# A change to a kernel

A Trainium2 kernel in Tile for eight cores. Each change is traced through the code before it is run; then its result is given, and at the end why.

## The inputs

From the reference program:

~~~python
D_MODEL = 1024
BATCH = 1
SEQ = 1024
DEPTH = 2
CHUNK = 64
Q_BLOCK = 128
HEAD_DIM = 64
ROPE_THETA = 10000.0
EPS = 1e-6
N_HEADS_TOTAL = D_MODEL // HEAD_DIM
SB_HEADS = N_HEADS_TOTAL // 4
SB_WIDTH = SB_HEADS * HEAD_DIM
SW_HEADS = N_HEADS_TOTAL // 2
SW_KV_HEADS = SW_HEADS // 4
SW_WINDOW = 128
SW_WINDOW_CHUNKS = SW_WINDOW // CHUNK
SW_WIDTH = SW_HEADS * HEAD_DIM
ML_HEADS = N_HEADS_TOTAL // 4
ML_NOPE = HEAD_DIM
ML_ROPE = HEAD_DIM // 2
ML_V = HEAD_DIM
ML_Q_RANK = D_MODEL // 4
ML_KV_RANK = D_MODEL // 8
ML_WIDTH = ML_HEADS * ML_V
MIX_WIDTH = SB_WIDTH + SW_WIDTH + ML_WIDTH
D_FF = 4 * D_MODEL
IN_SB = 3 * SB_WIDTH
IN_SW = SW_WIDTH + 2 * SW_KV_HEADS * HEAD_DIM
IN_ML = ML_Q_RANK + ML_KV_RANK + ML_ROPE
IN_WIDTH = IN_SB + IN_SW + IN_ML
kernel_name = "hybrid_stickbreak_swa_mla_block"
_drawn_inputs = setup_float32
def setup_float32(seed: int = 0) -> dict:
    key = jax.random.key(0)
    ks = jax.random.split(key, 16)
    def nrm(k, shape, scale):
        return jax.random.normal(k, shape, jnp.float32) * scale
    def gain(k, shape):
        return 1.0 + 0.02 * jax.random.normal(k, shape, jnp.float32)
    return {
        "x": nrm(ks[0], (BATCH, SEQ, D_MODEL), 1.0),
        "attn_norm": gain(ks[1], (DEPTH, D_MODEL)),
        "w_in": nrm(ks[2], (DEPTH, D_MODEL, IN_WIDTH), D_MODEL ** -0.5),
        "mla_q_norm": gain(ks[3], (DEPTH, ML_Q_RANK)),
        "mla_kv_norm": gain(ks[4], (DEPTH, ML_KV_RANK)),
        "w_mla_uq": nrm(ks[5], (DEPTH, ML_Q_RANK, ML_HEADS * (ML_NOPE + ML_ROPE)), ML_Q_RANK ** -0.5),
        "w_mla_ukv": nrm(ks[6], (DEPTH, ML_KV_RANK, ML_HEADS * (ML_NOPE + ML_V)), ML_KV_RANK ** -0.5),
        "sink_logits": nrm(ks[7], (DEPTH, SW_HEADS), 0.5),
        "group_norm": gain(ks[8], (DEPTH, MIX_WIDTH)),
        "w_out": nrm(ks[9], (DEPTH, MIX_WIDTH, D_MODEL), MIX_WIDTH ** -0.5),
        "mlp_norm": gain(ks[10], (DEPTH, D_MODEL)),
        "w_mlp_in": nrm(ks[11], (DEPTH, D_MODEL, D_FF), D_MODEL ** -0.5),
        "w_mlp_out": nrm(ks[12], (DEPTH, D_FF, D_MODEL), D_FF ** -0.5),
        "final_norm": gain(ks[13], (D_MODEL,)),
    }
def setup_float32(seed=0):
    import zlib
    import numpy as np
    out = dict(_drawn_inputs(seed))
    spreads = {}
    factors = {'mla_q_norm': 8.0,
     'mla_kv_norm': 4.655,
     'sink_logits': 8.0,
     'group_norm': 3.171,
     'mlp_norm': 3.036,
     'final_norm': 2.711}
    for name, (base, spread) in spreads.items():
        noise = np.random.default_rng([zlib.crc32(name.encode()), seed]).standard_normal(out[name].shape)
        drawn = base * np.exp(spread * noise) if base else spread * noise
        out[name] = __import__('jax').numpy.asarray(drawn.astype(out[name].dtype))
    for name, factor in factors.items():
        out[name] = (out[name] * factor).astype(out[name].dtype)
    return out
def setup_inputs():
    return {k: jnp.asarray(v).astype(jnp.bfloat16) for k, v in setup_float32(0).items()}
~~~

## The kernel

This version passes the check below. Parts that the changes do not touch are left out, as marked.

~~~python
import numpy as np
import ml_dtypes
import concourse.bass as bass
from concourse import mybir
BF = mybir.dt.bfloat16
F32 = mybir.dt.float32
HF = mybir.dt.float16
AF = mybir.ActivationFunctionType
OP = mybir.AluOpType
AX = mybir.AxisListType
EPS = 1e-6
ALL = ("core_a", "core_b", "hbm")
GROUPS = [list(range(8))]
NEG = -30000.0
L = 2
def input_shard_spec():
    return {
        "x": (None, ALL, None),
        "sink_logits": (None, ALL),
        "w_mlp_in": (None, None, ALL),
        "w_mlp_out": (None, ALL, None),
    }
def _const_tables():
    i = np.arange(128)
    ident = np.eye(128)
    negtri = np.where(i[:, None] >= i[None, :], -8.0, 0.0)
    def perm(n):
        p = np.zeros((n, n))
        h = n // 2
        for d in range(h):
            p[d + h, d] = -1.0
            p[d, d + h] = 1.0
        return p
    perm128 = np.zeros((128, 128))
    perm128[:64, :64] = perm(64)
    perm128[64:, 64:] = perm(64)
    permml = np.zeros((128, 128))
    permml[64:96, 64:96] = perm(32)
    common = np.concatenate([ident, negtri, perm128, permml], axis=1)
    half = []
    for h in range(2):
# ... lines 42 to 53 stand in the diff
        ang = pos[None, :] * inv[:, None]
        return np.cos(ang).astype(np.float32), np.sin(ang).astype(np.float32)
    c, s = tab(64)
    csw, ssw = np.tile(c, (4, 1)), np.tile(s, (4, 1))
    c, s = tab(32)
    cml = np.concatenate([np.ones((64, 1024)), c, c, np.zeros((32, 1024))])
# ... lines 60 to 72 stand in the diff
        def __init__(self, eng):
            self.eng = eng
        def __getattr__(self, name):
            fn = getattr(self.eng, name)
            def call(*a, **k):
                i = fn(*a, **k)
                if pinned[0]:
                    tc.keep_in_program_order(i)
                return i
            return call
    V, S, T, G, GP = Ordered(nc.vector), Ordered(nc.scalar), Ordered(nc.tensor), nc.gpsimd, Ordered(nc.gpsimd)
    with tc.sbuf_pool(name="const", bufs=1) as cp, tc.sbuf_pool(name="wts", bufs=1) as wp, \
            tc.sbuf_pool(name="act", bufs=1) as ap, tc.sbuf_pool(name="tmp", bufs=1) as tp, tc.sbuf_pool(name="tmp2", bufs=2) as tp2, \
            tc.psum_pool(name="ps", bufs=1) as pp:
        def warm(n, to):
            for _ in range(n):
                T.matmul(to, ident, common[:, 0:2, :], start=True, stop=True, skip_group_check=True)
        def bank(b, shape=(128, 512), dt=F32, name="bank"):
            return pp.tile(list(shape), dt, tag=f"b{b}", name=name)
        x_tok = ap.tile([128, 1024], BF, tag="o_sw", name="x_tok")
        nc.sync.dma_start(out=x_tok[:], in_=ins["x"][0])
        common = cp.tile([128, 4, 128], HF, name="common")
        nc.sync.dma_start(out=common[:], in_=common_d[:, :].rearrange("p (a b) -> p a b", b=128))
        ident, negtri, perm128, permml = (common[:, j, :] for j in range(4))
        flat = cp.tile([128, 7, 128], HF, name="flat")
        for j, v in enumerate((-8.0, 1.0, 1 / 128, 1 / 256, 1 / 512, 1 / 1024, -NEG / 8)):
            nc.vector.memset(flat[:, j, :], v)
        negones, ones, o128, o256, o512, o1024, big = (flat[:, j, :] for j in range(7))
        exp_set = [S.preload_act_table_set("natural_log_exp_and_others")]
        identb = cp.tile([128, 128], BF, name="identb")
        nc.vector.tensor_copy(identb[:], ident)
        gst = cp.tile([64, 128], BF, name="gst")
        nc.vector.memset(gst[:], 0.0)
        sink1 = cp.tile([1, 2], BF, name="sink1")
        with tc.issue_after(exp_set[0].ins):
            gsa = cp.tile([16, 128], BF, name="gsa")
            nc.scalar.dma_start(out=gsa[:], in_=ins["attn_norm"].rearrange("l (k p) -> (l k) p", p=128))
            for r0, nm, pat in ((48, "mla_q_norm", "l (k p) -> (l k) p"), (52, "mla_kv_norm", "l (k p) -> (l k) p"),
                                (16, "mlp_norm", "l (k p) -> (l k) p"), (32, "group_norm", "l (k p) -> (l k) p"), (56, "final_norm", "(k p) -> k p")):
                src = ins[nm].rearrange(pat, p=128)
                nc.scalar.dma_start(out=gst[r0:r0 + src.shape[0], :], in_=src)
            nc.scalar.dma_start(out=sink1[:], in_=ins["sink_logits"].rearrange("l o -> o l"))
        r_vsw = cp.tile([128, 8, 128], HF, name="r_vsw")
        vwin = cp.tile([128, 8, 128], HF, name="vwin")
        r_vml = cp.tile([128, 8, 128], HF, name="r_vml")
        r_sb = cp.tile([128, 8, 192], HF, name="r_sb")
        r_sw = cp.tile([128, 8, 256], HF, name="r_sw")
        r_ml = cp.tile([128, 8, 128], HF, name="r_ml")
        r_mlq = cp.tile([128, 8, 64], HF, name="r_mlq")
        onesb = cp.tile([128, 128], BF, name="onesb")
# ... lines 123 to 142 stand in the diff
            tc.add_manual_dep(a.ins, b.ins.name, NS, reason="order")
        def act_exp(*a, **k):
            i = S.activation(*a, **k)
            after(i, exp_set[0])
            return i
        SY = mybir.DependencyInfo(mybir.DependencyClass.Sync, mybir.DependencyReason.DATA)
        def load(out, in_, src=None):
            d = nc.sync.dma_start(out=out, in_=in_)
            if src is not None:
                tc.add_manual_dep(d.ins, src.ins.name, SY, reason="prefetch order")
        def alloc_in():
            l = len(Wml)
            Wml.append(wp.tile([128, 8, 416], BF, tag="wml", name=f"wml{l}"))
            Wsb.append(wp.tile([128, 8, 768], BF, tag="wsb", name=f"wsb{l}"))
            Wsw.append(wp.tile([128, 8, 768], BF, tag="wsw", name=f"wsw{l}"))
            Wuq.append(wp.tile([128, 2, 384], BF, tag="wuq", name=f"wuq{l}"))
            Wukv.append(wp.tile([128, 512], BF, tag="wukv", name=f"wukv{l}"))
        def chunks_in(l):
            wv = ins["w_in"][l].rearrange("(k p) n -> p k n", p=128)
            out = []
            for k0 in (0, 4):
                out.append([(Wml[l][:, k0:k0 + 4, :], wv[:, k0:k0 + 4, 1536:1952])])
            out.append([(Wuq[l][:], ins["w_mla_uq"][l].rearrange("(k p) n -> p k n", p=128)), (Wukv[l][:], ins["w_mla_ukv"][l])])
            for t, lo in ((Wsb[l], 0), (Wsw[l], 768)):
                for k0 in (0, 4):
                    out.append([(t[:, k0:k0 + 4, :], wv[:, k0:k0 + 4, lo:lo + 768])])
            return out
        def chunks_out(l):
            Wo.append(wp.tile([128, 8, 1024], BF, tag="wo", name=f"wo{l}"))
            W1.append(wp.tile([128, 8, 512], BF, tag="w1", name=f"w1{l}"))
            W2.append(wp.tile([128, 4, 1024], BF, tag="w2", name=f"w2{l}"))
            out = []
            for t, nm, kc, ks in ((Wo, "w_out", 8, 2), (W1, "w_mlp_in", 8, 4), (W2, "w_mlp_out", 4, 2)):
                wv = ins[nm][l].rearrange("(k p) n -> p k n", p=128)
                for k0 in range(0, kc, ks):
                    out.append([(t[l][:, k0:k0 + ks, :], wv[:, k0:k0 + ks, :])])
# ... lines 179 to 192 left out
        gains = cp.tile([128, 64], F32, name="gains")
        gO = cp.tile([64, L, 16], F32, name="gO")
        def load_gains0():
            gps = bank(0, (128, 16), F32, "gpsa")
            T.matmul(gps[:], gsa[:], ident[0:16, 0:16], start=True, stop=True)
            V.tensor_copy(gains[:, 0:16], gps[:])
        def load_gains():
            gps = bank(0, (128, 64), F32, "gps")
            T.matmul(gps[:], gst[:], ident[0:64, 0:64], start=True, stop=True)
# ... lines 202 to 204 left out
        sinkb = cp.tile([128, 2], F32, name="sinkb")
        sink8 = cp.tile([128, 2], F32, name="sink8")
        def load_sinks():
# ... lines 208 to 210 left out
            V.tensor_scalar(sink8[:], sps[:], 8.0, None, OP.mult)
        def fold_w1(l, ks):
            for k in ks:
                tc.keep_in_program_order(nc.vector.tensor_scalar(W1[l][:, k, :], W1[l][:, k, :], gains[:, 16 + 8 * l + k:17 + 8 * l + k], None, OP.mult))
        def rsqrt_eps(out, ms):
            n = int(np.prod(out.shape[1:]))
            lg = tp.tile([128, 256], F32, tag="lg", name="lg")
# ... lines 218 to 222 left out
        def a2a(pairs, stream, pattern="R p S f -> S p R f", rep=None):
# ... lines 224 to 232 left out
        def scaled(src, col, n, name):
            t = tp2.tile([128, 8, n], F32, tag="xgn", name=name)
            V.tensor_tensor(t[:], src, gains[:, col:col + 8].unsqueeze(2).to_broadcast([128, 8, n]), OP.mult)
            return t
        def joint_rstd(ps, b, name):
            c, n = PIECES[ps[0]][0], sum(PIECES[p][1] for p in ps)
            sq = tp2.tile([128, 8, n], BF, tag=f"sqp{n}", name="sqp_" + name)
            for p in ps:
                o = PIECES[p][0] - c
                S.activation(sq[:, :, o:o + PIECES[p][1]], X[p][:], AF.Square)
# ... lines 243 to 249 left out
        def norm_sq(p, col):
            n = PIECES[p][1]
            sq = tp2.tile([128, 8, n], BF, tag="sqp32", name="sqp")
            S.activation(sq[:], X[p][:], AF.Square)
            xs = scaled(X[p][:], col, n, "xs")
            return [xs, sq, n, None]
        def norm_ms(st):
            _, sq, n, _ = st
            ms = st[3] = bank(5, (128, 256), F32, "msn")
            for k in range(8):
                T.matmul(ms[:, 0:n], o1024, sq[:, k, :], start=(k == 0), stop=(k == 7))
        def norm_out(st, dst):
            xs, _, n, ms = st
# ... lines 263 to 265 left out
            V.tensor_tensor(dst, xs[:], rs[:, 1, :].unsqueeze(1).to_broadcast([128, 8, n]), OP.mult)
        class Proj:
            def __init__(self, l):
                self.l = l
                self.st = {}
                self.hT = ap.tile([128, 8, 128], HF, tag="hT", name="hT")
                self.h = [(0, 64, self.hT[:, :, 0:64]), (64, 64, self.hT[:, :, 64:128]), (0, 128, self.hT[:])]
                self.s_ml = ap.tile([96, 8, 128], HF, tag="s_ml", name="s_ml")
                self.s_mlq = ap.tile([96, 8, 64], HF, tag="s_mlq", name="s_mlq")
                self.s_vml = ap.tile([128, 8, 64], HF, tag="s_vml", name="s_vml")
                self.s_sb = ap.tile([64, 8, 192], HF, tag="s_sb", name="s_sb")
                self.s_vsb = ap.tile([128, 8, 64], HF, tag="s_vsb", name="s_vsb")
                self.s_sw = ap.tile([64, 8, 256], HF, tag="s_sw", name="s_sw")
                self.s_vsw = ap.tile([128, 8, 64], HF, tag="s_vsw", name="s_vsw")
                self.swq = self.sbv = None
                self.wa = tp.tile([128, 5, 128], HF, tag="wa", name="wa")
                self.wb = tp.tile([128, 5, 128], HF, tag="wb", name="wb")
                self.lat = self.sbp = self.sbk = None
            def norm(self, ps):
# ... lines 285 to 287 left out
                for p, x in zip(ps, xs):
                    o, pn = PIECES[p][0] - c, PIECES[p][1]
                    V.tensor_tensor(hT[:, :, o:o + pn], x[:], r[:, o:o + pn].unsqueeze(1).to_broadcast([128, 8, pn]), OP.mult)
            def norm_sq(self, p):
                st = norm_sq(p, 8 * self.l)
                self.st[p] = st
            def norm_ms(self, p):
                norm_ms(self.st[p])
            def norm_out(self, p):
                c, n, hT = self.h[p // 2]
                o, pn = PIECES[p][0] - c, PIECES[p][1]
                norm_out(self.st[p], hT[:, :, o:o + pn])
# ... lines 300 to 342 left out
            def latents(self):
                l, lat = self.l, self.lat
                self.sql = sql = tp.tile([128, 3, 128], BF, tag="sql", name="sql")
                S.activation(sql[:], lat[:, 0:3, :], AF.Square)
                self.kra = kra = tp.tile([96, 2, 128], HF, tag="kra", name="kra")
                V.tensor_tensor(kra[64:96, 0, :], lat[64:96, 3, :], rope[64:96, 2, :], OP.mult)
                V.tensor_tensor(kra[64:96, 1, :], lat[64:96, 3, :], rope[64:96, 3, :], OP.mult)
# ... lines 350 to 356 left out
            def lat_norm(self):
                self.lr = tp.tile([128, 2, 128], F32, tag="lr", name="lr")
                rsqrt_eps(self.lr[:], self.lms[:, 0:2, :])
            def lat_out(self):
                l, lat = self.l, self.lat
                self.cT = cT = tp.tile([128, 3, 128], HF, tag="cT", name="cT")
                for m, gc, li in ((0, 48 + 2 * l, 0), (1, 49 + 2 * l, 0), (2, 52 + l, 1)):
                    V.scalar_tensor_tensor(cT[:, m, :], lat[:, m, :], gains[:, gc:gc + 1], self.lr[:, li, :], OP.mult, OP.mult)
            def evac_sb(self):
                sbp = self.sbp
                sview = self.s_sb[:].rearrange("p (t q h) f -> p t q h f", t=2, q=2)
                for par in range(2):
                    r0 = 64 * par
                    S.copy(sview[:, :, par, :, 128:192], sbp[r0:r0 + 64].rearrange("p t (h f) -> p t h f", h=2))
# ... lines 371 to 373 left out
            def sb_v(self):
                vv = self.s_vsb[:].rearrange("p (j h) f -> p j h f", h=2)
                S.copy(vv[:, :, 0, :], self.sbv[:].rearrange("p (j f) -> p j f", f=64))
                V.tensor_copy(vv[:, :, 1, :], vv[:, :, 0, :])
            def send_sb(self):
                a2a([(r_sb[0:64], self.s_sb[:])], "sb")
            def send_v(self):
                r_vsb = ap.tile([128, 8, 64], HF, tag="r_vsb", name="r_vsb")
                a2a([(r_vsw[:, :, 0:64], self.s_vsw[:]), (r_vsb[:], self.s_vsb[:]), (r_vml[:, :, 0:64], self.s_vml[:])], "v")
                return r_vsb
            def up(self):
# ... lines 385 to 395 left out
                T.matmul(krp[64:96], ident[64:96, 64:96], self.kra[64:96, 0, :], start=True, stop=False)
                T.matmul(krp[64:96], permml[64:96, 64:96], self.kra[64:96, 1, :], start=False, stop=True)
                self.qml, self.kml, self.vml, self.krp = qml, kml, vml, krp
            def sw_rope_q(self, i):
                c, n, _ = self.h[i]
                for dst, ti in ((self.wa, 0), (self.wb, 1)):
                    V.tensor_tensor(dst[:, 0:4, c:c + n], self.swq[:, :, c:c + n], rope[:, ti:ti + 1, c:c + n].to_broadcast([128, 4, n]), OP.mult)
            def sw_rope_k(self):
                for dst, ti in ((self.wa, 0), (self.wb, 1)):
                    V.tensor_tensor(dst[:, 4, :], self.swkv[:, 0, :], rope[:, ti, :], OP.mult)
            def sw_rot(self):
# ... lines 407 to 410 left out
                T.matmul(qrot[:], ident, wa[:, 0:4, :], start=True, stop=False)
                T.matmul(qrot[:], perm128, wb[:, 0:4, :], start=False, stop=True)
                T.matmul(krot, ident, wa[:, 4, :], start=True, stop=False)
                T.matmul(krot, perm128, wb[:, 4, :], start=False, stop=True)
                gv = s_sw[:].rearrange("p (g i) f -> p g i f", g=2)
                S.copy(wview[:, :, 0, 0:128], qrot[0:64])
                for g in range(2):
                    V.tensor_copy(gv[:, g, 0, 128:256], krot[64 * g:64 * g + 64])
                S.copy(wview[:, :, 1, 0:128], qrot[64:128])
                V.tensor_copy(gv[:, :, 1:4, 128:256], gv[:, :, 0:1, 128:256].to_broadcast([64, 2, 3, 128]))
            def sw_v(self):
                gv = self.s_vsw[:].rearrange("p (g i) f -> p g i f", g=2)
                S.copy(gv[:, :, 0, :], self.swkv[:, 1, :].rearrange("p (g f) -> p g f", g=2))
                V.tensor_copy(gv[:, :, 1:4, :], gv[:, :, 0:1, :].to_broadcast([128, 2, 3, 64]))
            def send_sw(self):
                a2a([(r_sw[0:64], self.s_sw[:])], "sw")
            def ml_rope(self):
                qml = self.qml
                self.qa = qa = tp.tile([96, 4, 128], HF, tag="qa", name="qa")
                self.qb = qb = tp.tile([96, 4, 128], HF, tag="qb", name="qb")
                V.tensor_tensor(qb[64:96], qml[64:96], rope[64:96, 3:4, :].to_broadcast([32, 4, 128]), OP.mult)
                V.tensor_tensor(qa[:], qml[0:96], rope[0:96, 2:3, :].to_broadcast([96, 4, 128]), OP.mult)
            def ml_k(self):
                s_ml = self.s_ml
                mview = s_ml[:].rearrange("p (j h) f -> p j h f", h=2)
                S.copy(s_ml[64:96, 0, 0:128], self.krp[64:96])
                S.copy(mview[0:64, :, 0, 0:128], self.kml[0:64])
            def ml_v(self):
                vv = self.s_vml[:].rearrange("p (j h) f -> p j h f", h=2)
                S.copy(vv[:, :, 0, :], self.vml.rearrange("p (j f) -> p j f", f=64))
# ... lines 441 to 446 left out
            def ml_rot(self):
                qrp = bank(6 if self.l else 7, (128, 4, 128), F32, "qrp")
                T.matmul(qrp[0:96], ident[0:96, 0:96], self.qa[:], start=True, stop=False)
                T.matmul(qrp[0:96], permml[64:96, 0:96], self.qb[64:96], start=False, stop=True)
                S.copy(self.s_mlq[:].rearrange("p (j h) f -> p j h f", h=2), qrp[0:96].rearrange("p j (h f) -> p j h f", h=2))
            def send_ml(self):
                a2a([(r_ml[0:96], self.s_ml[:]), (r_mlq[0:96], self.s_mlq[:])], "ml")
        def table(name, behind):
            pre = S.preload_act_table_set(name)
            for i in behind:
                after(pre, i)
            return pre
        pinned[0] = True
        xps = bank(2, (128, 8, 128), BF, "xps")
        for k in range(8):
            T.transpose(xps[:, k, :], x_tok[:, 128 * k:128 * k + 128], identb[:])
        X = []
        for p, (c, n) in enumerate(PIECES):
            X.append(ap.tile([128, 8, n], F32, tag=f"x{p}", name=f"x{p}"))
# ... lines 466 to 469 left out
        warm(8, pr.lat[:, 0:2, :])
        pr.norm((0, 1))
        warm(3, pr.lat[:, 0:2, :])
# ... lines 473 to 483 left out
        for l in range(L):
            if l == 0:
# ... lines 486 to 491 left out
                warm(4, bank(0, name="pre")[:, 0:256].rearrange("p (a b) -> p a b", b=128))
# ... lines 493 to 514 left out
            rO = ap.tile([64, 16, 128], HF, tag="rO", name="rO")
            offs = [(0, 0), (1, 0), (2, 0), (3, 0), (4, 0), (3, 320), (2, 384), (1, 448)]
            zb, zv = {}, {}
            def sb_scores(kbs):
                for kb in kbs:
                    b_, o_ = offs[kb]
                    if b_ not in zb:
                        zb[b_] = bank(b_, name=f"z{b_}")
                    zv[kb] = z = zb[b_][:, o_:o_ + 64 * (8 - kb)]
                    T.matmul(z.rearrange("p (r f) -> p r f", f=64), r_sb[:, kb, 0:128], r_sb[:, kb:8, 128:192], start=(kb < 5), stop=False, skip_group_check=True)
                    T.matmul(z[:, 0:64], ident, sbmask, start=False, stop=True, skip_group_check=True)
            spw = ap.tile([128, 2, 8, 512], HF, tag="ys", name="spw")
            sp, wt = spw[:, 0], spw[:, 1]
            def softplus(kbs):
                for kb in kbs:
                    n = 64 * (8 - kb)
                    i = S.activation(sp[:, kb, 512 - n:512], zv[kb], AF.Softplus, scale=0.125)
                    after(i, spt)
                    sps_i.append(i)
            sps_i = []
            smx = [tp.tile([128, 2, 4], F32, tag=f"smx{i}", name="smx") for i in range(2)]
            swd = [tp.tile([128, 2, 4, 128], BF, tag=f"swd{i}", name="swd") for i in range(2)]
            ptw = [tp.tile([128, 4, 128], HF, tag=f"ptw{i}", name="ptw") for i in range(2)]
            o_sw = ap.tile([64, 8, 128], HF, tag="o_sw", name="o_sw")
            swb = [None, None]
            smb = [tp.tile([128, 2, 4], BF, tag=f"smb{i}", name="smb") for i in range(2)]
            def diag(out, m, eng=V):
                eng.tensor_tensor(out, identb[:].unsqueeze(1).to_broadcast([128, 4, 128]), m.unsqueeze(2).to_broadcast([128, 4, 128]), OP.mult)
            def sw_scores(i):
                swb[i] = bank(6 + i, (128, 4, 128), F32, f"sw{i}")
                for r in range(4 * i, 4 * i + 4):
                    sc = swb[i][:, r % 4, :]
                    T.matmul(sc[64:128, :], r_sw[:, r, 64:128], r_sw[:, r, 128:256], start=True, stop=True, skip_group_check=True)
                    T.matmul(sc[0:64, 0:64], r_sw[:, r, 0:64], r_sw[:, r, 128:192], start=True, stop=True, skip_group_check=True)
                    if r > 0:
                        T.matmul(sc[0:64, 64:128], r_sw[:, r, 0:64], r_sw[:, r - 1, 192:256], start=True, stop=True, skip_group_check=True)
                    else:
                        T.matmul(sc[0:64, 64:128], negones[0:1, 0:64], big[0:1, 0:64], start=True, stop=True, skip_group_check=True)
            def sw_max(i):
                V.reduce_max(smx[i][:, 0], swb[i][:], axis=AX.X)
                V.tensor_scalar(smb[i][:, 0], smx[i][:, 0], sink8[:, l:l + 1], None, OP.max)
                diag(swd[i][:, 0], smb[i][:, 0])
            def sw_sink(i):
                act_exp(smb[i][:, 1], smb[i][:, 0], AF.Exp, bias=sinkb[:, l:l + 1], scale=-0.125)
                diag(swd[i][:, 1], smb[i][:, 1], GP)
            def sw_exp(i):
                st = bank(6 + i, (128, 4, 128), F32, f"swt{i}")
                T.matmul(st[:], negb[:], swd[i][:, 0], start=True, stop=False, skip_group_check=True)
                for r in range(4 * i, 4 * i + 4):
                    sc = st[:, r % 4, :]
                    T.matmul(sc[0:64, :], r_sw[:, r, 128:192], r_sw[:, r, 0:128], start=False, stop=True, skip_group_check=True)
                    T.matmul(sc[64:128, 64:128], r_sw[:, r, 192:256], r_sw[:, r, 64:128], start=False, stop=True, skip_group_check=True)
                    if r > 0:
                        T.matmul(sc[64:128, 0:64], r_sw[:, r - 1, 192:256], r_sw[:, r, 0:64], start=False, stop=True, skip_group_check=True)
                    else:
                        T.matmul(sc[64:128, 0:64], negones[0:1, 0:64], big[0:1, 0:64], start=False, stop=True, skip_group_check=True)
                return act_exp(ptw[i][:], st[:], AF.Exp, scale=0.125)
            def sw_pv(i):
                osw = bank(6 + i, (128, 4, 128), F32, f"osw{i}")
                for r in range(4 * i, 4 * i + 4):
                    oc = osw[:, r % 4, :]
                    T.matmul(oc[:, 64:128], r_vsw[:, r, :], ptw[i][:, r % 4, 64:128], start=(r % 4 == 0), stop=False, skip_group_check=True)
                    T.matmul(oc[:, 0:64], vwin[:, r, :], ptw[i][:, r % 4, 0:64], start=False, stop=False, skip_group_check=True)
                T.matmul(osw[64:128], onesb[:, 0:64], swd[i][:, 1], start=False, stop=True, skip_group_check=True)
                sums = tp2.tile([64, 4, 128], F32, tag="xgn", name="sums")
                act_exp(sums[:], osw[64:128], AF.Ln)
                act_exp(sums[:], sums[:], AF.Exp, scale=-1.0)
# ... lines 582 to 618 stand in the diff
            def sb_weights(kb):
                n = 64 * (8 - kb)
                if kb < 7:
                    T.matmul(zv[kb][:, 64:n], negones, suffix[:, kb, 512 - n + 64:512], start=False, stop=False, skip_group_check=True)
                T.matmul(zv[kb], negtri, sp[:, kb, 512 - n:512], start=False, stop=True, skip_group_check=True)
                return act_exp(wt[:, kb, 512 - n:512], zv[kb], AF.Exp, scale=0.125)
            sqo = ap.tile([64, 16, 128], BF, tag="s_sw", name="sqo")
            rg = tp.tile([128, 3, 128], HF, tag="rg", name="rg")
            oN = ap.tile([128, 8, 128], HF, tag="oN", name="oN")
            rOg = ap.tile([64, 16, 128], HF, tag="rOg", name="rOg")
            wps = []
            GR = ((0, 4, o256), (4, 12, o512), (12, 16, o256))
            gmsb = {}
            def go_sq(g):
                a, b, mat = GR[g]
                gms = gmsb[g] = bank((0, 1, 2)[g], (128, 256), F32, "gms")[:, 0:128]
                G.tensor_tensor(rOg[:, a:b, :], rO[:, a:b, :], gO[:, l, a:b].unsqueeze(2).to_broadcast([64, b - a, 128]), OP.mult)
                V.tensor_tensor(sqo[:, a:b, :], rO[:, a:b, :], rO[:, a:b, :], OP.mult)
            def go_ms(g):
                a, b, mat = GR[g]
                gms = gmsb[g]
                for j in range(a, b):
                    T.matmul(gms[:], mat[0:64, :], sqo[:, j, :], start=(j == a), stop=(j == b - 1))
            def go_rs(g):
                rsqrt_eps(rg[:, g, :], gmsb[g][:])
            def go_n(g):
                a, b, mat = GR[g]
                src = rOg[:, a:b, :].rearrange("p (k q) f -> p k q f", q=2)
                nk = (b - a) // 2
                for par in range(2):
                    V.tensor_tensor(oN[64 * par:64 * par + 64, a // 2:b // 2, :], src[:, :, par, :], rg[0:64, g:g + 1, :].to_broadcast([64, nk, 128]), OP.mult)
            def go_mm(g, hs=(0, 1)):
                a, b, mat = GR[g]
                if not wps:
                    wps.extend(bank(6 + i, (128, 8, 64), F32, f"wps{i}") for i in range(2))
                for h in hs:
                    for m in range(8):
                        for k in range(a // 2, b // 2):
                            T.matmul(wps[h][:, m, :], Wo[l][:, k, 128 * m:128 * m + 128], oN[:, k, 64 * h:64 * h + 64], start=(k == 2 and m == 0), stop=(k == 7), skip_group_check=True)
            def sb_out():
                osb = bank(0, name="osb")
                for kb in range(8):
# ... lines 661 to 667 stand in the diff
                sums = tp2.tile([64, 4, 128], F32, tag="xgn", name="sums")
                flat_s = sums[:].rearrange("p a b -> p (a b)")
                act_exp(flat_s, oml[0][64:128, :], AF.Ln)
                for c in (0, 256):
                    act_exp(flat_s[:, c:c + 256], flat_s[:, c:c + 256], AF.Exp, scale=-1.0)
                    done = V.tensor_tensor(o_ml[:].rearrange("p r f -> p (r f)")[:, c:c + 256], oml[0][0:64, c:c + 256], flat_s[:, c:c + 256], OP.mult)
                a2a([(rO[:, 12:16, :].rearrange("p j (h f) -> p (j h) f", h=2), o_ml[:])], "oml")
                return done
            def warmz(n):
                for _ in range(n):
                    T.matmul(zb[4][:, 256:512].rearrange("p (a b) -> p a b", b=128), ident, common[:, 0:2, :], start=False, stop=True, skip_group_check=True)
            if l == 0:
                sb_scores((2, 6, 3, 5))
                pr.ml_rot()
                pr.ml_dup()
                pr.send_ml()
                pr.ml_v()
                spt = table("softplus", [])
                after(spt, exp_set[0])
                sb_scores((4,))
                softplus((6, 5, 4))
                pr.sw(2)
                pr.sw_rope_k()
                pr.sw_rope_q(2)
                softplus((3, 2))
                warmz(5)
                pr.sw_rot()
                warmz(4)
# ... lines 696 to 700 left out
            else:
# ... lines 702 to 716 left out
                sw_scores(1)
                ml_max(1)
                sw_max(1)
                warmz(4)
            exp_set[0] = table("natural_log_exp_and_others", sps_i)
            suffix = ap.tile([128, 8, 512], HF, tag="yra", name="suffix")
            for kb in range(1, 8):
                G.memset(suffix[:, kb, 64 * kb:64 * kb + 64], 0.0)
            GP.tensor_copy(vwin[0:64, :, 0:64], r_vsw[0:64, :, 0:64])
            GP.tensor_copy(vwin[64:128, 1:8, 0:64], r_vsw[64:128, 0:7, 0:64])
            def suffix_sum(kbs):
                for kb in kbs:
                    n = 64 * (7 - kb)
                    GP.tensor_tensor(suffix[:, kb, 512 - n:512], sp[:, kb + 1, 512 - n:512], suffix[:, kb + 1, 512 - n:512], OP.add)
            suffix_sum((6, 5, 4, 3))
            for i_ in (5, 6, 7):
                feed(sps_i[i_])
            if l == 0:
                ml_max(0)
                ml_max(1)
                pre = bank(6, name="pre")
                warm(8, pre[:, 0:256].rearrange("p (a b) -> p a b", b=128))
                sw_scores(0)
# ... lines 740 to 786 stand in the diff
            pre = bank(3, name="pre")
            go_sq(2)
            go_ms(2)
            go_mm(0, (1,))
            warm(4, pre[:, 0:256].rearrange("p (a b) -> p a b", b=128))
            fold_w1(l, range(0, 4))
            go_rs(2)
            go_n(2)
            go_mm(2)
            warm(12, pre[:, 0:256].rearrange("p (a b) -> p a b", b=128))
            x1, hx, xg = [], [], []
            hxa = ap.tile([128, 4, 8, 8, 32], BF, tag="ys", name="hxa")
            for p, (c, n) in enumerate(PIECES):
                xg.append(ap.tile([128, 8, n], BF, tag=f"xg{p}", name=f"xg{p}"))
                hx.append(hxa[:, p])
                V.tensor_tensor(xg[p][:], wps[p // 2][:, :, c % 64:c % 64 + n], X[p][:], OP.add)
                with tc.issue_after(sent.ins):
                    a2a([(hx[p], xg[p][:])], f"ag{p}", rep="R p k f -> S p R k f")
            fold_w1(l, range(4, 8))
            for p, (c, n) in enumerate(PIECES):
                x1.append(ap.tile([128, 8, n], F32, tag=f"x1{p}", name=f"x1{p}"))
                pinned[0] = True
                V.tensor_tensor(x1[p][:], wps[p // 2][:, :, c % 64:c % 64 + n], X[p][:], OP.add)
# ... lines 810 to 812 left out
            yra = ap.tile([128, 4, 8, 256], BF, tag="yra", name="yra")
            ysa = ap.tile([128, 2, 8, 8, 32], BF, tag="hm", name="ysa")
            r2 = ap.tile([128, 128], F32, tag="r2", name="r2")
            last = l + 1 == L
            if last:
                oall = wp.tile([128, 8, 1024], BF, tag="wo", name="oall")
            def mlp_norm():
                sq = tp.tile([128, 8, 128], BF, tag="sq", name="sq_mlp")
                for p, (c, n) in enumerate(PIECES):
                    S.activation(sq[:, :, c:c + n], x1[p][:], AF.Square)
                ms2 = bank(5, (128, 256), F32, "ms2")[:, 0:128]
                def fill():
                    for k in range(8):
                        T.matmul(ms2, o1024, sq[:, k, :], start=(k == 0), stop=(k == 7))
                    lg2 = tp.tile([128, 256], F32, tag="lg", name="lg2")
# ... lines 828 to 831 left out
            def mlp_in(p, m):
                c, n = PIECES[p]
                nt = 8 * n
                if m == 0:
                    hms[p] = ap.tile([128, 4, nt], BF, tag=f"hm{p % 2}", name="hm")
# ... lines 837 to 839 left out
                rl = tp2.tile([128, nt], BF, tag="rl", name="rl")
                S.activation(rl[:, 0:nt], hp[:, 0:nt], AF.Relu)
                h_i = V.tensor_tensor(hms[p][:, m, :], rl[:, 0:nt], rl[:, 0:nt], OP.mult)
                if m % 2 == 0:
                    feed(h_i)
            def mlp_out(p, m2):
# ... lines 846 to 857 left out
                else:
                    S.copy(dst, src)
# ... lines 860 to 863 left out
            def pool_sum(p):
                acc = accs[p] = tp2.tile([128, 8, PIECES[p][1]], F32, tag="dl", name="acc")
                acc = acc[:].rearrange("p m f -> p (m f)")
                for r in range(1, 8):
                    if r < 5:
                        mids[p] = summed[p] = G.tensor_tensor(acc, yra[:, p, 0, :] if r == 1 else acc, yra[:, p, r, :], OP.add)
                    else:
                        summed[p] = G.tensor_tensor(acc, yra[:, p, 0, :] if r == 1 else acc, yra[:, p, r, :], OP.add)
            def reduce_piece(p):
# ... lines 873 to 876 left out
                else:
                    red = bank(4, name="red")
                    for r in range(8):
                        T.matmul(red[:, 0:8 * n], identb[:], yra[:, p, r, :], start=(r == 0), stop=(r == 7))
                    dl = tp2.tile([128, 8, n], F32, tag="dl", name="dl")
                V.tensor_tensor(dl[:], red[:, 0:8 * n].rearrange("p (m f) -> p m f", f=n), r2[:, c:c + n].unsqueeze(1).to_broadcast([128, 8, n]), OP.mult)
                X[p] = ap.tile([128, 8, n], F32, tag=f"x{p}", name=f"x{p}")
                V.tensor_tensor(X[p][:], dl[:], x1[p][:], OP.add)
            fin = {}
            def final_sq(p):
                n = PIECES[p][1]
                xs = tp2.tile([128, 8, n], BF, tag="xsb", name="xsb")
                V.tensor_tensor(xs[:], X[p][:], gains[:, 56:64].unsqueeze(2).to_broadcast([128, 8, n]), OP.mult)
                sq = tp2.tile([128, 8, n], BF, tag="sqp32", name="sqf")
                S.activation(sq[:], X[p][:], AF.Square)
                fin[p] = xs, sq
            def final_ms(p):
# ... lines 894 to 898 left out
                if p < 2:
                    ops = bank(4, (128, 8, 128), BF, "ops")
                    ops = [ops[:, 0:4], ops[:, 4:8]]
                else:
                    ops = [bank(b, (128, 4, 128), BF, "ops")[:] for b in ((6, 7), (0, 1))[p - 2]]
                for k in range(8):
                    T.transpose(ops[k // 4][0:n, k % 4, :], xs[:, k, :], identb[:])
                fin[p] = ms, ops
            def final_out(p):
# ... lines 908 to 912 left out
                ofin = fin[p] = ap.tile([128, 1024], BF, tag=("ofin0", "ofin1", "o_sw", "oN")[p], name="ofin")
                S.activation(ofin[c:c + n, 0:512], ops[0][0:n].rearrange("p k f -> p (k f)"), AF.Copy, scale=rs[0:n, 1:2])
                V.tensor_scalar(ofin[c:c + n, 512:1024], ops[1][0:n].rearrange("p k f -> p (k f)"), rs[0:n, 1:2], None, OP.mult)
            def final_send(p):
                c, n = PIECES[p]
                with tc.issue_after(mids[min(p + 1, 2)].ins):
                    a2a([(oall[c:c + n], fin[p][c:c + n, :])], f"ag{p}", rep="R p f -> S p R f")
# ... lines 920 to 923 left out
            def at(p, step, f, *a):
                todo.setdefault((p, step), []).append(do(f, *a))
# ... lines 926 to 929 left out
            if not last:
# ... lines 931 to 935 left out
            for q in range(3):
                at(q + 1, 4, pool_sum, q)
                if q < 2:
# ... lines 939 to 942 left out
                    if last:
# ... lines 944 to 948 left out
            for p in range(NP):
                if p + 1 < NP:
                    seq.append((p + 1, 0))
# ... lines 952 to 954 left out
            for p, st in seq:
                run(p, st)
            if last:
# ... lines 958 to 975 left out
~~~

## The check

Each version is built for the chip and then run in the instruction-level simulator with its race detector on. The run must end, and the outputs must be finite and agree with the reference within bounds. A version can fail by a data race, a semaphore race, a deadlock, NaN or inf, wrong values, a read of memory that it has not written, or a refusal by the build. The simulator fills memory that was never written with NaN and refuses most reads of bytes that still belong to an earlier tile. Tile gives a tile its slot at its first write; tiles of one tag take their slots in the order in which the code first writes them, while other ready work may be reordered; a deadlock over slots is found when the kernel is built.

## Change 1, to the kernel above

~~~diff
--- before.py
+++ after.py
@@ -42,12 +42,16 @@
         k = np.arange(128)[:, None]
         q = np.arange(64)[None, :]
         sb = np.where(k < 64 * h + q, 0.0, NEG)
-        row = np.arange(128)[:, None]
-        kc = np.arange(256)[None, :] // 64
-        lim = np.where(row < 64, h, 2 + h)
-        ml = np.where(kc <= lim, 0.0, NEG)
+        qi = np.arange(512)[None, :] // 64
+        ic = np.arange(16)[:, None]
+        ml = np.zeros((128, 512))
+        ml[97:113] = np.where((qi // 2 == ic // 4) & (ic % 4 > 2 * (qi % 2) + h), NEG, 0.0)
         half.append(np.concatenate([sb, ml], axis=1))
-    half = np.stack(half).reshape(256, 320)
+    half = np.stack(half).reshape(256, 576)
+    kc = np.arange(1024)[None, :] // 64
+    keyrow = np.zeros((17, 1024))
+    keyrow[0] = 64.0
+    keyrow[1:] = np.where(kc == np.arange(16)[:, None], 240.0, 0.0)
     pos = np.arange(1024, dtype=np.float32)
     def tab(dim):
         inv = (1.0 / (np.float32(10000.0) ** (np.arange(0, dim, 2, dtype=np.float32) / np.float32(dim)))).astype(np.float32)
@@ -60,13 +64,14 @@
     sml = np.concatenate([np.zeros((64, 1024)), s, s, np.zeros((32, 1024))])
     rope = np.stack([csw, ssw, cml, sml], axis=1)
     rope = rope.reshape(128, 4, 8, 128).transpose(2, 0, 1, 3).reshape(8 * 128, 512)
-    return common, half, rope
+    return common, half, rope, keyrow
 def kernel(tc, ins, outs):
     nc = tc.nc
     bf = ml_dtypes.bfloat16
-    common_np, half_np, rope_np = _const_tables()
+    common_np, half_np, rope_np, keyrow_np = _const_tables()
     common_d = nc.inline_tensor(common_np.astype(np.float16), name="k_common")
     half_d = nc.inline_tensor(half_np.astype(np.float16), name="k_half")
+    keyrow_d = nc.inline_tensor(keyrow_np.astype(np.float16), name="k_keyrow")
     rope_d = nc.inline_tensor(rope_np.astype(np.float16), name="k_rope")
     pinned = [False]
     class Ordered:
@@ -123,20 +128,22 @@
         negb = cp.tile([128, 128], BF, name="negb")
         epst = cp.tile([128, 1], F32, name="epst")
         nc.vector.memset(epst[:], EPS)
-        half = cp.tile([128, 320], HF, name="half")
+        half = cp.tile([128, 64], HF, name="half")
         rope = cp.tile([128, 4, 128], HF, name="rope")
         pid = nc.gpsimd.partition_id()
         hsel = pid % 2
         nc.gpsimd.dma_start(out=rope[:], in_=rope_d[bass.ds(pid * 128, 128), :].rearrange("p (a b) -> p a b", b=128))
-        nc.gpsimd.dma_start(out=half[:], in_=half_d[bass.ds(hsel * 128, 128), :])
-        sbmask, mlmask = half[:, 0:64], half[:, 64:320]
+        nc.gpsimd.dma_start(out=half[:], in_=half_d[bass.ds(hsel * 128, 128), 0:64])
+        sbmask = half[:]
         nc.gpsimd.memset(onesb[:], 1.0)
         nc.gpsimd.memset(negb[:], -1.0)
         for t in (r_vsw, vwin, r_vml):
             nc.gpsimd.memset(t[:, :, 64:128], 1.0)
         nc.gpsimd.memset(vwin[64:128, 0, :], 0.0)
-        for t, n in ((r_sb, 64), (r_sw, 64), (r_ml, 96), (r_mlq, 96)):
+        for t, n in ((r_sb, 64), (r_sw, 64), (r_ml, 96)):
             nc.gpsimd.memset(t[n:128], 0.0)
+        nc.gpsimd.dma_start(out=r_mlq[96:128], in_=half_d[bass.ds(hsel * 128 + 96, 32), 64:576].rearrange("p (a b) -> p a b", b=64))
+        nc.gpsimd.dma_start(out=r_ml[96:113], in_=keyrow_d[:, :].rearrange("p (a b) -> p a b", b=128))
         Wml, Wsb, Wsw, Wuq, Wukv, Wo, W1, W2 = [], [], [], [], [], [], [], []
         NS = mybir.DependencyInfo(mybir.DependencyClass.NoSync, mybir.DependencyReason.DATA)
         def after(a, b):
@@ -582,37 +589,38 @@
                 V.tensor_tensor(o_sw[:, 4 * i:4 * i + 4, :], osw[0:64], sums[:], OP.mult)
             pt = ap.tile([128, 8, 512], HF, tag="hm", name="pt")
             msc = 96.0 ** -0.5
-            mld = tp.tile([128, 4, 128], BF, tag="mld", name="mld")
+            mld = tp.tile([128, 4], HF, tag="mld", name="mld")
             mmx = tp.tile([128, 4, 4], F32, tag="mmx", name="mmx")
             MP = ((3, 0, 512), (3, 512, 512), (2, 0, 512), (2, 512, 256), (1, 0, 512), (0, 0, 256))
             MB = ((7, 5, 5, 4, 5, 4), (5, 5, 5, 4, 5, 4))[l]
+            rows = {}
             def ml_max(j):
                 i, c, n = MP[j]
-                b = MB[j]
                 last = c + n == 256 * (i + 1)
-                sc = bank(b, (128, 512), F32, f"s{i}{c}")
-                T.matmul(sc[:, 0:n].rearrange("p (b f) -> p b f", f=128), r_mlq[:, 2 * i:2 * i + 2, :].rearrange("p r f -> p (r f)"), r_ml[:, c // 128:(c + n) // 128, 0:128], start=True, stop=not last, skip_group_check=True)
-                if last:
-                    T.matmul(sc[:, n - 256:n], ident, mlmask, start=False, stop=True, skip_group_check=True)
+                if j == 0 and l:
+                    V.memset(r_mlq[96:97], 0.0)
+                sc = bank(MB[j], (128, 512), F32, f"s{i}{c}")
+                T.matmul(sc[:, 0:n].rearrange("p (b f) -> p b f", f=128), r_mlq[:, 2 * i:2 * i + 2, :].rearrange("p r f -> p (r f)"), r_ml[:, c // 128:(c + n) // 128, 0:128], start=True, stop=True, skip_group_check=True)
                 V.reduce_max(mmx[:, i, c // 512:c // 512 + 1], sc[:, 0:n], axis=AX.X)
                 if last:
                     if c:
                         V.tensor_tensor(mmx[:, i, 0:1], mmx[:, i, 0:1], mmx[:, i, 1:2], OP.max)
-                    V.tensor_scalar(mld[:, i, :], identb[:], mmx[:, i, 0:1], -1.0, OP.mult, OP.mult)
+                    V.tensor_scalar(mld[:, i:i + 1], mmx[:, i, 0:1], -1.0 / 64, None, OP.mult)
+                    rows[i] = sc
+            def ml_row(i):
+                T.matmul(rows[i][96:97, 0:128], mld[:, i:i + 1], ident, start=True, stop=True, skip_group_check=True)
+                V.tensor_copy(r_mlq[96:97, 2 * i:2 * i + 2, :], rows[i][96:97, 0:128].rearrange("p (a b) -> p a b", b=64))
             def ml_exp(kbs, b):
                 i = kbs[0] // 2
                 w = 128 * (4 - i)
                 st = bank(b, (128, len(kbs), w), F32, f"mt{kbs[0]}")
                 for a, kb in enumerate(kbs):
-                    sc = st[:, a, :]
-                    T.matmul(sc, onesb[:], mld[:, i:4, :], start=(a == 0), stop=False, skip_group_check=True)
-                    T.matmul(sc, r_ml[:, kb, 0:128], r_mlq[:, 2 * i:8, :], start=False, stop=False, skip_group_check=True)
-                    T.matmul(sc[:, 0:128], mlmask[:, 128 * (kb % 2):128 * (kb % 2) + 128], ident, start=False, stop=True, skip_group_check=True)
+                    T.matmul(st[:, a, :], r_ml[:, kb, 0:128], r_mlq[:, 2 * i:8, :], start=(a == 0), stop=True, skip_group_check=True)
                 return act_exp(pt[:, kbs[0]:kbs[0] + len(kbs), 512 - w:512], st[:], AF.Exp, scale=msc)
             oml = []
             def ml_pv(kbs):
                 if not oml:
-                    oml.append(bank(5, name="oml"))
+                    oml.append(bank(4, name="oml"))
                 for kb in kbs:
                     c = 128 * (kb // 2)
                     T.matmul(oml[0][:, c:512], r_vml[:, kb, :], pt[:, kb, c:512], start=(kb == 7), stop=(kb == 0), skip_group_check=True)
@@ -661,7 +669,7 @@
                     n = 64 * (8 - kb)
                     T.matmul(osb[0:64, 512 - n:512], r_vsb[:, kb, :], wt[:, kb, 512 - n:512], start=(kb == 0), stop=(kb == 7), skip_group_check=True)
                 o_sb = ap.tile([64, 8, 64], HF, tag="o_sb", name="o_sb")
-                S.copy(o_sb[:], osb[0:64, :].rearrange("p (r f) -> p r f", f=64))
+                V.tensor_copy(o_sb[:], osb[0:64, :].rearrange("p (r f) -> p r f", f=64))
                 a2a([(rO[:, 0:4, :].rearrange("p j (h f) -> p (j h) f", h=2), o_sb[:])], "osb")
             def ml_out():
                 o_ml = ap.tile([64, 8, 64], HF, tag="o_ml", name="o_ml")
@@ -740,47 +748,51 @@
                 sw_max(0)
                 sw_scores(1)
                 sw_max(1)
-                warm(4, bank(5, name="pre")[:, 0:256].rearrange("p (a b) -> p a b", b=128))
+                warmz(4)
             feed(sb_weights(7))
+            ml_row(3)
             sb_weights(6)
             sb_weights(5)
             ml_max(2)
             feed(sb_weights(4))
             feed(sw_exp(0))
             sw_sink(0)
-            suffix_sum((2,))
             ml_max(3)
             sw_exp(1)
             sw_sink(1)
-            suffix_sum((1, 0))
+            suffix_sum((2, 1, 0))
             ml_max(4)
             sb_weights(3)
+            ml_row(2)
             ml_max(5)
+            ml_row(1)
+            ml_exp((6, 7), 3)
             sw_pv(0)
-            sb_weights(2)
-            ml_exp((6, 7), 3)
             sw_pv(1)
             a2a([(rO[:, 4:12, :], o_sw[:])], "osw")
+            ml_row(0)
+            sb_weights(2)
+            ml_exp((4, 5), 2)
             sb_weights(1)
-            ml_exp((4, 5), 2)
+            ml_exp((3,), 5)
+            ml_exp((2,), 3)
             sb_weights(0)
-            ml_exp((3,), 4)
-            ml_exp((2,), 3)
+            ml_exp((1,), 1)
+            ml_exp((0,), 2)
+            ml_pv((7, 6, 5, 4))
             sb_out()
-            ml_pv((7, 6, 5, 4))
-            ml_exp((1,), 1)
             go_sq(1)
-            ml_exp((0,), 2)
             go_ms(1)
             go_rs(1)
             ml_pv((3, 2, 1, 0))
-            go_sq(0)
             go_n(1)
-            go_ms(0)
             sent = ml_out()
             feed(sent)
             feed(sent)
-            go_mm(1)
+            go_mm(1, (0,))
+            go_sq(0)
+            go_ms(0)
+            go_mm(1, (1,))
             go_rs(0)
             go_n(0)
             go_mm(0, (0,))
~~~

### Trace

1. The hunks in order.
- Tables: `half` becomes 256x576 (sb mask in 0:64, 512 query-column masks in rows 97..112); new `keyrow` is 17x1024.
- Signature: `keyrow_d` is added.
- Constants: the `half` tile shrinks to 64 columns, `mlmask` goes, the `r_mlq` memset goes, and DMAs fill `r_mlq[96:128]` and `r_ml[96:113]`.
- ML: `mld` becomes [128,4] HF, the mask matmuls go, `rows` and `ml_row` are new, `ml_exp` is one matmul per block, `oml` moves from bank 5 to bank 4.
- `sb_out`: the copy goes from S to V.
- Schedule: `warmz(4)` replaces the warm in bank 5; ml_row, ml_exp, ml_pv, go_* and suffix_sum are reordered; `go_mm(1)` is split.

2. Shapes. `sb` is 128x64 and `ml` is 128x512, so two halves give 256x576. The slice `ml[97:113]` is 16x512, matching `qi` (1x512) against `ic` (16x1). `hsel * 128 + 96` plus 32 rows ends at 128 or 256. Columns 64:576 are 512 values, split 8x64, equal to an `r_mlq` row. Keyrow is 17 rows of 8x128, equal to `r_ml[96:113]`. Both are whole contiguous rows in dim 0.

3. Does every contracted row hold defined bytes? `r_ml` is memset on 96:128, then the DMA overwrites 96:113, a tracked write after write; rows 113..127 stay 0. `r_mlq[96:128]` comes wholly from DMA: row 96 zero, 97..112 masks, 113..127 zero. Rows 0:96 of both come from `send_ml`. All 128 rows are written.

4. Is the mask the same? The old one, for pair i and its last 256 keys, masked chunk kc > h for query rows below 64 and kc > 2+h otherwise. The new one for query block qi and chunk ic masks when `qi // 2 == ic // 4` and `ic % 4 > 2 * (qi % 2) + h`. With qi=5, h=1: limit 3, no mask; qi=4, h=0: chunks 9, 10, 11 masked, as before. Future pairs (ic//4 > qi//2) are unmasked, but `ml_max` stops at 256*(i+1) keys and `ml_exp` takes only columns 2i:8, so none is used. The product -30000*240 = -7.2e6 is finite in fp32, and times 0.102 its exp is 0. Each operand fits fp16.

5. Is the row maximum applied once and correctly? `mld = -max/64`, `ml_row` multiplies by `ident` to get a [1,128] row, and keyrow row 0 is 64, giving -max. Gains of 8 and 4.655 put the score spread around 300, so max/64 is a few tens, well inside fp16. The rounding shifts a query's numerator and its ones-column denominator alike, so it cancels.

6. Does `ml_max` ever see a nonzero row 96? In layer 0 it starts at 0. `ml_row(3)` writes blocks 6:8 after ml_max 0 and 1; ml_max(2), (3) read 4:6 before `ml_row(2)`; ml_max(4) reads 2:4 and ml_max(5) reads 0:2, before `ml_row(1)` and `ml_row(0)`. In layer 1 the memset at `j == 0 and l` clears all of row 96 before the first matmul; it waits for layer 0's readers because it writes bytes of the tile that they read. The layer-1 call of ml_max(0) is in left-out lines. The mask rows are never rewritten.

7. Are the rows ready for `ml_exp`? (6,7) reads blocks 6:8, after `ml_row(3)`. (4,5) reads 4:8, after row 2. (3) and (2) read 2:8, after row 1. (1) and (0) read 0:8, after `ml_row(0)`. Each holds.

8. Is `rows[i]` still owning its bank? Layer 0, MB=(7,5,5,4,5,4): rows[3] is bank 5, used by `ml_row(3)` before ml_max(2) takes bank 5. The old warm in bank 5 would have stood between, and it has become `warmz(4)`. rows[2] is bank 4, used before ml_max(5). rows[1] is bank 5, used before `ml_exp((3,), 5)`. rows[0] is bank 4, used before `ml_pv`. Layer 1 differs only in j=0 on bank 5, released by its reduce before ml_max(1). The printed end of that branch has no bank-5 tile after ml_max(1).

9. `warmz(4)` in layer 0 writes zb[4] columns 256:512; zv[4] is 256 wide at offset 0, and sb_weights(4) still follows, so the tile is live and its scores are untouched.

10. Other banks. Bank 3 holds z3 and z5; both weights precede `ml_exp((6, 7), 3)`. Bank 2 holds z2 and z6; sb_weights(2) precedes `ml_exp((4, 5), 2)`. Bank 1 holds z1 and z7, done before `ml_exp((1,), 1)`. Bank 0 goes z0, osb, then gms of group 0 after `sb_out`. Bank 4 holds z4, done before ml_max(3). Widths: 2x128, 2x256, 384, 384, 512, 512, each within 512. For a=1 the start=False matmul lands on bits cleared by a=0's start, so it overwrites, as the Trainium skill's PSUM page states for trn2.

11. Is the `ml_row` matmul legal? Stationary is [128,1] fp16, moving [128,128] fp16, output at partition 96, one row. The skill's TensorE page allows output starts at 0/32/64/96, and one column fits a 32-column tile. VectorE reads PSUM partition 96 and writes fp16 SBUF at 96: one PSUM input, SBUF output. start=True clears only quadrant 3 of that bank, whose scores the reduce has already consumed.

12. Order and cycles. suffix_sum((2,1,0)) still precedes sb_weights(2). In `ml_row` PE waits for V's `mld`, then V waits for PE: both forward in code order. V meets `go_sq(1)`, needing the osw exchange, before `ml_out`; osw is sent earlier on every core, so no core waits on a later send. `go_sq(0)` follows the osb send likewise.

13. Split `go_mm(1)`: half 0 starts bank 6 at k=2, m=0; half 1 starts bank 7 the same way; go_mm(0,...) for each follows its start. `ml_pv` starts at kb=7, stays on one bank-4 tile, and no other b4 tile intervenes before `ml_out` reads it. The V copy in `sb_out` reads PSUM 0:64 and writes SBUF, legal.

14. Weighing: no failure is established. The riskiest new access is the one-row PSUM matmul at partition 96 with the copy into row 96 of `r_mlq`; bank ownership is closed by `ml_row(3)` standing before `ml_max(2)`, and the stale row by `V.memset(r_mlq[96:97], 0.0)`. A residual doubt is the builder's view of column tile 96. The forecast is a pass.

Verdict before the run: it passes the check (chance of passing: 82 in 100).

### Result

The version passed the check.

## Why change 1 passed

A near version deadlocked:

~~~text
concourse.bass_interp.DeadlockException: Deadlock detected!
Tile hxa_1037 (needed by I-1041, InstRemoteDMABroadcastHostgenTriggerAnt from kernel.py::231) is waiting for a slot of tag 'ys' of pool 'act' (bufs=1); all of that tag's slots are held by spw_445.
Tile pre_662 (needed by I-663, InstMatmult from kernel.py::83) is waiting for a slot of tag 'b5' of pool 'ps' (bufs=1); all of that tag's slots are held by s3512_616.
Tile yra_1083 (needed by I-1220, InstRemoteDMABroadcastHostgenTriggerAnt from kernel.py::231) is waiting for a slot of tag 'yra' (without tag= or offset=, a tile's tag is its name) of pool 'act' (bufs=1); all of that tag's slots are held by suffix_596.
[cut]
~~~

From that version to this one:

~~~diff
--- before.py
+++ after.py
@@ -749,5 +749,5 @@
                 sw_scores(1)
                 sw_max(1)
-                warm(4, bank(5, name="pre")[:, 0:256].rearrange("p (a b) -> p a b", b=128))
+                warmz(4)
             feed(sb_weights(7))
             ml_row(3)
~~~

The change makes `ml_row(i)` touch the score tile again through `rows[i]`: a matmul into `rows[i][96:97, 0:128]` and a copy out of it. The score tile kept in `rows[i]`, the last one of each pair i, therefore has to hold its one-slot bank past its `reduce_max`. The tightest place is bank 5 in layer 0: `MB` gives j=1 bank 5, so `rows[3]` is the tile `s3512`, and its last use is in `ml_row(3)`, after `feed(sb_weights(7))`.

The near version still had `warm(4, bank(5, name="pre")...)` between `ml_max(1)` and `ml_row(3)`. Its message says that `pre_662`, needed by the matmul I-663, waits for tag `b5`, held by `s3512_616`. The warm matmul that first writes `pre` stands before `ml_row(3)` in the code and in the pinned PE order, so `pre` needs the slot before `s3512` has had its last accesses. Of those accesses the matmul stands later in the PE order that `Ordered` pins, behind the blocked warm matmul, and the copy waits for that matmul: a cycle. The `ys` and `yra` lines of the message are likely downstream of it.

`warmz(4)` writes `zb[4][:, 256:512]`, a tile already live, and takes no new slot. The next bank-5 tile, from `ml_max(2)`, comes after `ml_row(3)`. The remaining `rows` tiles are likewise read before their bank's next tile.

The trace in hindsight. The forecast was right. Step 8 decided it: it named bank 5, `ml_row(3)` before `ml_max(2)`, and the old warm that "would have stood between", which is the near version's fault; step 9 settled the replacement's target. Step 13 is false in "no other b4 tile intervenes before `ml_out` reads it" only if unseen code adds one; the printed order shows none. Step 4's recount holds: qi=4, h=0 masks ic 9, 10, 11; qi=5, h=1 masks none. Step 5's "score spread around 300" is an estimate that the printed gains and widths support (8 x 4.655 x the root of 64 is about 298); a row maximum of three to four such spreads, divided by 64, is about 14 to 19, so "a few tens" is somewhat high, which does no harm in fp16. Steps 6 and 8 rest for layer 1 partly on left-out lines, as does step 3 for `send_ml`. The pass settles step 14's doubt about the builder accepting the output at partition 96; chip behaviour is not run.

To carry over. When a change adds a later use of a PSUM tile from a one-slot tag, check that no other tile of that tag is first written between its old last use and the new one, warm-up scratch tiles included.
